# A change to a kernel

A Trainium2 kernel in raw Bass. Each change is traced through the code before it is run; then its result is given, and at the end why.

## The inputs

From the reference program:

~~~python
D_MODEL = 1024
BATCH = 1
SEQ = 1024
DEPTH = 2
CHUNK = 64
N_META = 16
HEAD_DIM = 64
SB_HEADS = D_MODEL // 2 // HEAD_DIM
SWA_Q_HEADS = D_MODEL // 2 // HEAD_DIM
SWA_KV_HEADS = SWA_Q_HEADS // 4
SWA_GROUP = SWA_Q_HEADS // SWA_KV_HEADS
SWA_WINDOW = 128
WINDOW_CHUNKS = SWA_WINDOW // CHUNK
SB_BLOCK = 128
ROPE_THETA = 10000.0
NORM_EPS = 1e-6
SB_WIDTH = SB_HEADS * HEAD_DIM
SWA_Q_WIDTH = SWA_Q_HEADS * HEAD_DIM
SWA_KV_WIDTH = SWA_KV_HEADS * HEAD_DIM
D_MIX = SB_WIDTH + SWA_Q_WIDTH
D_IN = 4 * SB_WIDTH + 2 * SWA_Q_WIDTH + 2 * SWA_KV_WIDTH
kernel_name = "hybrid_stickbreak_swa_sink_meta"
_drawn_inputs = setup_inputs
def setup_inputs(seed: int = 0) -> dict:
    key = jax.random.key(seed)
    ks = jax.random.split(key, 7)
    f32 = jnp.float32
    x = jax.random.normal(ks[0], (BATCH, SEQ, D_MODEL), f32)
    meta_tokens = jax.random.normal(ks[1], (N_META, D_MODEL), f32)
    norm_g = 1.0 + 0.02 * jax.random.normal(ks[2], (DEPTH, D_MODEL), f32)
    w_in = jax.random.normal(ks[3], (DEPTH, D_MODEL, D_IN), f32) * D_MODEL ** -0.5
    w_out = jax.random.normal(ks[4], (DEPTH, D_MIX, D_MODEL), f32) * D_MIX ** -0.5
    sinks = 0.5 * jax.random.normal(ks[5], (DEPTH, SWA_Q_HEADS), f32)
    final_norm_g = 1.0 + 0.02 * jax.random.normal(ks[6], (D_MODEL,), f32)
    return {"x": x, "meta_tokens": meta_tokens, "norm_g": norm_g, "w_in": w_in,
            "w_out": w_out, "sinks": sinks, "final_norm_g": final_norm_g}
def setup_inputs(seed=0):
    import zlib
    import numpy as np
    out = dict(_drawn_inputs(seed))
    spreads = {}
    factors = {'norm_g': 4.528, 'sinks': 64.0, 'final_norm_g': 7.493}
    for name, (base, spread) in spreads.items():
        noise = np.random.default_rng([zlib.crc32(name.encode()), seed]).standard_normal(out[name].shape)
        drawn = base * np.exp(spread * noise) if base else spread * noise
        out[name] = __import__('jax').numpy.asarray(drawn.astype(out[name].dtype))
    for name, factor in factors.items():
        out[name] = (out[name] * factor).astype(out[name].dtype)
    return out
~~~

## The kernel

This version passes the check below. Parts that the changes do not touch are left out, as marked.

~~~python
from contextlib import ExitStack
import numpy as np
import concourse.bass as bass
from concourse import mybir
F32 = mybir.dt.float32
F32R = mybir.dt.float32r
ACT = mybir.ActivationFunctionType
ALU = mybir.AluOpType
AX = mybir.AxisListType
DEPTH, D, SEQ, META = 2, 1024, 1024, 16
L = META + SEQ
HD = 64
PAIRS = 4
KT = D // 128
BLOCKS = 1 + SEQ // 128
DIN = 3328
SCALE = HD ** -0.5
EPS = 1e-6
CHUNKS = [(0, 400), (400, 384), (784, 256)]
IN_TILES = DIN // 128
TILES = IN_TILES + KT
Z_RING, T_RING, PT_RING, O_RING = 2, 2, 5, 2
P_RING, P_SLOT = 3, 688
REST_RING = 3
def q_start(b):
    return 0 if b == 0 else META + 128 * (b - 1)
def n_queries(b):
    return META if b == 0 else 128
# ... lines 29 to 33 left out
    step = -(-nk // (8 * n)) * 8
# ... lines 35 to 42 left out
    for kind, s in (("sq", 0), ("sq", 1), ("sg", 0), ("sg", 1), ("sq", 2), ("sq", 3), ("sg", 2), ("sg", 3)):
# ... lines 44 to 47 left out
WEIGHT = dict(Z=1.0, T=0.6, R=0.0, AV=0.6, AV_rest=0.15, SZ=0.7, SD=0.0, ST=0.4, SAV=1.0, gate=0.0, split=0.0)
OUT_ORDER = [4, 5, 6, 7, 2, 3, 0, 1]
# ... lines 50 to 56 stand in the diff
def unit_chunk(r):
    return 0 if r == META_UNIT else chunk_of(META + 128 * r)
def units_until(hp, c):
# ... lines 60 to 66 stand in the diff
    def sb_unit(p):
        v, q, k, g = (proj(kind, p) for kind in "vqkg")
        v[2].append(("shift_v", p))
# ... lines 70 to 77 stand in the diff
        out = [list(task) for task in tasks] + [[], []]
        for i, task in enumerate(tasks):
# ... lines 80 to 86 left out
    def swa_fill():
# ... lines 88 to 90 left out
        first, second = proj("sg", 0), proj("sg", 1)
        tasks += [first[0], second[0], first[1], first[2], second[1], second[2]]
        for kind, s in (("sq", 2), ("sq", 3), ("sg", 2), ("sg", 3)):
# ... lines 94 to 96 left out
        for step in value:
            waiting.append(step)
        return turn + [waiting.pop(0) for _ in range(len(waiting) - len(value))]
    def sb_attention(p):
        scores = [[("Z", p, b, i) for i in range(len(key_segments(b)))] for b in range(BLOCKS)]
        out = scores[0] + scores[1]
        for b in range(BLOCKS):
# ... lines 104 to 108 left out
                turns = [("T", p, b, 0, tiles), ("T", p, b, 1, tiles)]
                done = [("AV", p, b, tiles, n == 0)] + ([("AV_rest", p, b)] if 4 * n + 4 >= b else [])
                values += [turns[:1], turns[1:] + lagged([], done)]
            ahead = scores[b + 1] if 1 <= b and b + 1 < BLOCKS else []
# ... lines 113 to 126 left out
    def merge(weighted, fill, lead, pace=1.0):
        total, at, n, out = sum(w for w, _ in weighted), 0.0, 0, []
        for w, step in weighted:
            out.append(step)
            at += w
            while n < len(fill) and (n + lead) * total <= at * len(fill) * pace:
                out += fill[n]
                n += 1
        for rest in fill[n:]:
            out += rest
# ... lines 137 to 143 stand in the diff
        steps += merge(sb_attention(p), fill, 0.5)
    steps += window[12] + [("SZ", 0)] + lagged([], []) + window[13] + [("SZ", 1), ("SD", 0)]
    steps += merge(swa_attention(0, HALF), window[14:24], 0.3, PACE[0])
    late = merge(swa_attention(HALF, len(UNITS)), window[24:], 0.3, PACE[1]) + lagged([], [])
    def insert(steps_in, after, by):
        at = max(late.index(step) for step in after) + 1
# ... lines 150 to 156 left out
        for part in range(3):
# ... lines 158 to 160 left out
    for (i, c), before in EARLY_OUTS.items():
# ... lines 162 to 168 left out
    for i, c in outs:
        j = IN_TILES + i
        steps += ([("proj", j, c)] if (i, c) not in EARLY_OUTS else []) + [("add", i, c)] * ((i, c) not in ADDED) + [("square", i, c)]
        waiting_sum.append(("sum", i, c))
        keep = 0 if i == KT - 1 else 1
        while len(waiting_sum) > keep:
            step = waiting_sum.pop(0)
            steps += [step] if step[1] else []
# ... lines 177 to 187 stand in the diff
    pt_left = {}
    proj_read, turn_read, pt_filled = [], [], []
    copies, v_parts = 0, 0
    h_at, sum_at, g_at = {}, {}, {}
    for step in STEPS:
        kind = step[0]
# ... lines 194 to 219 left out
        elif kind in ("T", "ST", "turn_v", "turn_sv"):
# ... lines 221 to 232 left out
        elif kind in ("AV", "AV_rest", "SAV"):
# ... lines 234 to 237 left out
            elif kind == "SAV":
                for part in ("main", "meta"):
                    if ("ST", step[1], part) in pt:
                        pt_left[pt["ST", step[1], part]] = nav
            nav += 1
    totals = dict(proj=np_, z=nz, turn=nt, pt=copies, av=nav)
# ... lines 244 to 249 stand in the diff
    if step_[0] == "T":
        LAST_TURN[step_[1] * BLOCKS + step_[2]] = TURN_AT[step_]
# ... lines 252 to 264 left out
def split_count(c, part, low=False):
# ... lines 266 to 276 left out
SPLIT_ROWS = [slice(0, 2), slice(2, 4), slice(4, 6), slice(6, 8)]
DVE_LINKS = 2 * 3 * (1 + PAIRS) + 5 * len(UNITS) - 2 + PAIRS * BLOCKS
def landed(j):
    return sum(16 * (3 if i >= IN_TILES else 2 if ORDER[i][0] in ("sq", "sg") else 1) for i in range(j % 2, j + 1, 2))
class Tally:
    def __init__(self, sem, per_layer, before=0):
        self.sem, self.per_layer, self.before = sem, per_layer, before
    def at(self, l, k):
        return l * self.per_layer + (self.before + k)
class Chain:
    def __init__(self, eng, sem, per_layer):
        self.eng, self.sem, self.per_layer, self.k, self.l = eng, sem, per_layer, 0, 0
# ... lines 289 to 292 left out
def build(nc, x, meta, params, w_in, w_out, ident_d, rope_d, stick_d, out, h_spill):
    with ExitStack() as ctx:
        def sb(name, shape, dt=F32):
            return ctx.enter_context(nc.sbuf_tensor(name, shape, dt))
        def sem(name):
            return ctx.enter_context(nc.semaphore(name))
        def sb_at(name, shape, offset, dt=F32):
# ... lines 300 to 305 left out
        X, mix = sb_at("X", [128, KT, L], x_base), sb_at("mix", [128, KT, L], mix_base)
        stick_qk = [sb_at("qk_even", [128, 4, L], x_base, F32R), sb_at("qk_odd", [128, 4, L], mix_base + 4 * ROW, F32R)]
        UH, UL = sb("UH", [128, KT, L], F32R), sb("UL", [128, KT, L], F32R)
        w_raw = sb("w_raw", [128, 2, KT, 128])
        WH, WL = sb("WH", [128, 2, KT, 128], F32R), sb("WL", [128, 2, KT, 128], F32R)
        vT = sb("vT", [128, L + 1])
        dvT = sb("dvT", [128, L])
        Vn = sb("Vn", [128, 26, 128])
        PT = sb("PT", [128, PT_RING, 512])
        v_end = sb("v_end", [128, 2, BLOCKS])
        ident, ones = sb("ident", [128, 128]), sb("ones", [128, 128])
        cosT, sinT = sb("cosT", [128, L]), sb("sinT", [128, L])
        stick = sb("stick", [128, 456])
        par = sb("par", [128, 16])
        nsink = sb("nsink", [128, 8])
        eps = sb("eps", [128, 1])
        small = sb("small", [128, P_RING, 24])
        rest_in = sb("rest_in", [32, 2, 2, 32])
        rest_T = sb("rest_T", [128, REST_RING, 64])
        SQ = sb_at("SQ", [128, 4, 2 * L], x_base, F32R)
        SKH, SKL = sb_at("SKH", [128, 16, 80], kv_base, F32R), sb_at("SKL", [128, 16, 80], kv_base + 5120, F32R)
        kv_stage = sb_at("kv_stage", [128, 2, 1280], kv_base)
        P_early, P_late = sb_at("P_early", [128, 2 * L], mix_base + 6 * ROW), sb_at("P_late", [128, 2 * L], x_base)
        psum = ctx.enter_context(nc.psum_tensor("psum", [128, 8, 512], F32))
        banks = [psum[:, i, :] for i in range(8)]
        proj_bank, z_bank, t_bank, o_bank = banks[0:2], psum[:, 2:4, :], banks[4:6], banks[6:8]
        n = PER_LAYER
        ident_in, consts_in = sem("ident_in"), sem("consts_in")
        x_in = [sem(f"x_in{i}") for i in range(BLOCKS)]
        consts_made = sem("consts_made")
        in_turned, in_copied_a, in_copied_v = sem("in_turned"), sem("in_copied_a"), sem("in_copied_v")
        in_squared = sem("in_squared")
        out_turned, out_ready_a, out_ready_v = sem("out_turned"), sem("out_ready_a"), sem("out_ready_v")
        out_stored = sem("out_stored")
# ... lines 340 to 355 stand in the diff
        v_shifted = Tally(sem("v_shifted"), 2 * PAIRS)
        sv_in, raw_in = Tally(sem("sv_in"), 3), Tally(sem("raw_in"), 3 * (1 + PAIRS))
        raw_swapped = [Tally(sem(f"raw_swapped{c}"), 64 * (1 + PAIRS)) for c in range(3)]
        rope_added, rope_high_made, rope_low_made = (
            Tally(sem(s), 3 * (1 + PAIRS)) for s in ("rope_added", "rope_high_made", "rope_low_made"))
        turned = Tally(sem("turned"), n["turn"])
        v_turned = Tally(sem("v_turned"), 3 * PAIRS + 5)
        z_full, z_read = Tally(sem("z_full"), n["z"]), Tally(sem("z_read"), n["z"])
        scanned = [Tally(sem(f"scanned{h}"), SCANS * PAIRS) for h in range(2)]
# ... lines 365 to 376 left out
        def w_parts(l, j):
            raw = w_raw[:, j % 2, :, :]
            if j < IN_TILES:
                kind, _, c = ORDER[j]
                if kind in ("sq", "sg"):
                    return [(raw[:, :, 64 * i:64 * i + 64],
                             w_in[l:l + 1, :, c + 256 * i:c + 256 * i + 64].rearrange("a (k p) n -> p (a k) n", p=128))
                            for i in range(2)]
                return [(raw, w_in[l:l + 1, :, c:c + 128].rearrange("a (k p) n -> p (a k) n", p=128))]
            c = OUT_ORDER[j - IN_TILES] * 128
            w = w_out[l:l + 1, :, c:c + 128]
            return [(raw[:, 0:PAIRS, :], w[:, 0:512, :].rearrange("a (k p) n -> p (a k) n", p=128))] + [
                (raw[64 * i:64 * i + 64, PAIRS:KT, :],
                 w[:, 512 + 256 * i:768 + 256 * i, :].rearrange("a (k p) n -> p (a k) n", p=64)) for i in range(2)]
# ... lines 391 to 418 left out
        def roped(c, e, low):
            first, count = 6 * c, CHUNKS[c][1] // 64
            meta_in = raw_of(0)[:, 0:META]
            tokens = raw_of(c)[:, CHUNKS[c][1] - 64 * count:CHUNKS[c][1]].rearrange("p (n t) -> p n t", t=64)
            if e:
                hp, j = divmod(e - 1, 2)
                to = SQ[:, 2 * hp + low, :]
                meta_part = (meta_in, to[:, META * j:META * j + META])
                part = (tokens, to[:, 32:].rearrange("p (n j t) -> p n j t", j=2, t=64)[:, first:first + count, j, :])
            else:
                to = SKL if low else SKH
                meta_part = (meta_in.unsqueeze(1).to_broadcast([128, 16, META]), to[:, :, 0:META])
                part = (tokens, to[:, first:first + count, META:80])
# ... lines 432 to 441 stand in the diff
            return [mix[:, 0, 0:D], mix[:, 1, 0:D], mix[:, 2, 0:D], vT[:, 1:1 + D], kv_stage[:, 0, 0:D],
                    kv_stage[:, 1, 0:D], cosT[:, 0:D], sinT[:, 0:D]][b - 1]
        def staged_out(i):
            return w_raw[:, i, :, :].rearrange("p k n -> p (k n)") if i < 2 else X[:, i, 0:D]
        def out_bank(i, half):
            return banks[(0, 4, 6)[i % 3] + half]
        block = ctx.enter_context(nc.Block())
        @block.sync
        def _(sp):
# ... lines 451 to 467 stand in the diff
                    sp.wait_ge(raw_in.sem, raw_in.at(l, 3 * e + c + 1))
                    if e == 0:
                        sp.wait_ge(turned.sem, turned.at(l, TURN_AT["turn_sv", 4] + 1))
# ... lines 471 to 490 left out
            for i in range(BLOCKS - 1):
# ... lines 492 to 494 left out
                sp.dma_start(out[128 * i:128 * (i + 1), :], staged_out(i)).then_inc(out_stored, 16)
            sp.wait_ge(out_stored, 16 * (BLOCKS - 1))
        @block.tensor
        def _(pe):
            def norm(l, c, ahead):
                pe.wait_ge(summed.sem, summed.at(l, SUM_AT[KT - 1, c] + (ahead - 1) * len(SUM_AT)))
                if c == 2:
                    pe.wait_ge(refined.sem, refined.at(l, 2))
# ... lines 503 to 529 stand in the diff
                    if use >= T_RING:
                        name, k = TURN_READ[use - T_RING]
                        pe.wait_ge(readers[name].sem, readers[name].at(l, k))
                    return t_bank[use % T_RING]
                def project(step):
# ... lines 535 to 562 stand in the diff
                    pe.wait_ge(v_shifted.sem, v_shifted.at(l, 2 * p + 2))
                    bank = turn_slot(TURN_AT[step])
                    if part == 2:
                        ins = pe.transpose(bank[0:32, 0:128], dvT[:, tile_start(8):L], ident[:])
# ... lines 567 to 571 left out
                def turn_sv(step):
                    part = step[1]
                    pe.wait_ge(sv_in.sem, sv_in.at(l, 3))
                    bank = turn_slot(TURN_AT[step])
# ... lines 576 to 614 left out
                    slots = [PT_AT["T", p, b, h, tiles] for h in range(2)]
# ... lines 616 to 669 left out
                def window_values(step):
# ... lines 671 to 677 left out
                    width = 32 if r == META_UNIT else 256
                    ins = pe.matmul(o[:, 0:width], Vn[0:48, V_META, :], PT[0:48, meta_slot % PT_RING, 0:width],
                                    start=True, stop=(r == META_UNIT))
                    if r != META_UNIT:
                        main_slot = PT_AT["ST", n_unit, "main"]
                        for u in range(2):
                            for g in range(2):
                                at = 256 * u + 128 * g
                                ins = pe.matmul(o[64 * g:64 * g + 64, 128 * u:128 * u + 128],
# ... lines 687 to 696 stand in the diff
                        turn_v(step)
# ... lines 698 to 728 left out
        def _(act):
            def root(l, c, ahead):
                act.wait_ge(norm_full.sem, norm_full.at(l, c + 1 + 3 * ahead))
                if c:
# ... lines 733 to 763 stand in the diff
                    if i == c == 0:
                        act.wait_ge(ml_made.sem, ml_made.at(l, 12))
                        act.dma_start(par[:], params[l + 1:l + 2, :, :].rearrange("a p n -> p (a n)"))\
                            .then_inc(par_in.sem, 16)
                    act.wait_ge(h_ready.sem, h_ready.at(l, H_AT[i, c]))
                    t = OUT_ORDER[i]
                    act.activation(mix[:, t, chunk_uses(c)], X[:, t, chunk_uses(c)], ACT.Square).then_inc(squared.sem, 1)
                def project(step):
# ... lines 772 to 775 left out
                    use, width = PROJ_AT[step], CHUNKS[c][1]
                    src = proj_bank[use % 2][:, 0:width]
                    act.wait_ge(proj_full.sem, proj_full.at(l, use + 1))
                    if kind == "v":
                        if c == 0 and p > 0:
                            act.wait_ge(v_shifted.sem, v_shifted.at(l, 2 * p))
# ... lines 782 to 788 stand in the diff
                        act.activation(stick_qk[p % 2][:, 0, chunk_uses(c)], src, ACT.Copy).then_inc(qh_made.sem, 1)
                    elif kind == "k":
# ... lines 791 to 794 left out
                        act.activation(stick_qk[p % 2][:, 2, chunk_uses(c)], src, ACT.Copy).then_inc(kh_made.sem, 1)
# ... lines 796 to 881 left out
                def window_scores(step):
# ... lines 883 to 887 left out
                    low, diff, total = (unit_numbers(n_unit, i) for i in (1, 2, 3))
                    act.activation(by_unit(diff, n_unit), by_unit(diff, n_unit), ACT.Exp).then_inc(sink_exp.sem, 1)
                    for g in range(2):
                        for u in range(units):
                            k, a = 2 * g + u, 64 if u == UNITS[n_unit][1] == 0 else 0
                            ins = act.activation(window_weights(n_unit)[:, k, a:w],
                                                 z_bank[0:nq, g, 144 * u + a:144 * u + w], ACT.Exp,
                                                 bias=low[:, k:k + 1], scale=SCALE, accum_out=total[:, k:k + 1])
                        ins.then_inc(z_read.sem, 1)
                def split(step):
                    _, c, part = step
                    act.wait_ge(proj_full.sem, proj_full.at(l, PROJ_AT["proj", IN_TILES - 1, c] + 1))
                    if part < 2:
                        act.wait_ge(o_done.sem, o_done.at(l, PAIRS * BLOCKS))
                    elif part == 2:
                        act.wait_ge(o_done.sem, o_done.at(l, PAIRS * BLOCKS + units_until(0, c)))
                    else:
# ... lines 905 to 916 stand in the diff
                        project(step)
# ... lines 918 to 938 left out
            for i in range(BLOCKS - 1):
                if i == 2:
                    act.wait_ge(u_scaled.sem, u_scaled.at(DEPTH, 3 * KT))
                for half in range(2 if i < OUT_BY_ACT else 1):
                    act.wait_ge(out_turned, 2 * i + half + 1)
                    act.activation(staged_out(i)[:, 512 * half:512 * half + 512], out_bank(i, half)[:, :], ACT.Copy)\
                        .then_inc(out_ready_a, 1)
        @block.vector
        def _(dve):
# ... lines 948 to 958 stand in the diff
                    dve.wait_ge(par_in.sem, par_in.at(l, 16 + 16 * ahead))
                    dve.tensor_scalar(nsink[:], par[:, 8:16], -1.0, None, ALU.mult).then_inc(refined.sem, 1)
                dve.wait_ge(rooted.sem, rooted.at(l, c + 1 + 3 * ahead))
                total = z_bank[:, c % 2, 0:width]
                r, t, y = PT[:, 0, 0:width], PT[:, 1, 0:width], PT[:, 2, 0:width]
                k = 1 + 3 * c + refined.per_layer * ahead
                dve.scalar_tensor_tensor(out=t, in0=total, scalar=D * EPS, in1=r, op0=ALU.add, op1=ALU.mult)\
                    .then_inc(refined.sem, 1)
                dve.wait_ge(refined.sem, refined.at(l, k + 1))
                dve.scalar_tensor_tensor(out=t, in0=t, scalar=-0.5 * D ** 0.5, in1=r, op0=ALU.mult, op1=ALU.mult)\
                    .then_inc(refined.sem, 1)
                dve.wait_ge(refined.sem, refined.at(l, k + 2))
# ... lines 971 to 1008 stand in the diff
                link = chain.link
                def split_w(j):
# ... lines 1011 to 1019 stand in the diff
                                          ALU.subtract).then_inc(wl_made.sem, 1)
                def sum_squares(step):
                    _, i, c = step
                    dve.wait_ge(squared.sem, squared.at(l, H_AT[i, c]))
# ... lines 1024 to 1037 left out
                def project(step):
# ... lines 1039 to 1041 left out
                    use, width = PROJ_AT[step], CHUNKS[c][1]
# ... lines 1043 to 1159 left out
                def window_out(step):
# ... lines 1161 to 1165 left out
                    rows = slice(PAIRS + 2 * hp, PAIRS + 2 * hp + 2)
                    if r == META_UNIT:
                        o, to = o_bank[g % O_RING][:, 0:32].rearrange("p (j t) -> p j t", j=2), mix[:, rows, 0:META]
                    else:
                        a = META + 128 * r
                        o = o_bank[g % O_RING][:, 0:256].rearrange("p (u j t) -> p j u t", u=2, j=2)
                        to = mix[:, rows, a:a + 128].rearrange("p j (u t) -> p j u t", u=2)
# ... lines 1173 to 1176 left out
                def gate_window(c):
# ... lines 1178 to 1180 left out
                    dve.tensor_tensor(o, o, X[:, 2:4, chunk_uses(c)], ALU.mult).then_inc(gated.sem, 1)
                def split_low(step):
                    _, c, part = step
                    dve.wait_ge(mh_made.sem, mh_made.at(l, split_count(c, part)))
# ... lines 1185 to 1198 stand in the diff
                        project(step)
                    elif kind == "shift_v":
                        shift_v(step[1])
                    elif kind == "add":
# ... lines 1203 to 1219 left out
                    elif kind == "split_low":
                        split_low(step)
# ... lines 1222 to 1252 stand in the diff
    half = HD // 2
    inv = np.power(np.float32(10000.0), -np.arange(half, dtype=np.float32) / np.float32(half)).astype(np.float32)
    ang = (np.arange(L, dtype=np.float32)[None, :] * inv[:, None]).astype(np.float32)
    rope_tables = np.stack([np.tile(np.cos(ang), (4, 1)), np.tile(np.concatenate([-np.sin(ang), np.sin(ang)]), (2, 1))]).astype(np.float32)
    ident = np.eye(128, dtype=np.float32)
    stick = np.zeros((128, 456), np.float32)
# ... lines 1259 to 1282 left out
~~~

## The check

Each version is built for the chip and then run in the instruction-level simulator with its race detector on. The run must end, and the outputs must be finite and agree with the reference within bounds. A version can fail by a data race, a semaphore race, a deadlock, NaN or inf, wrong values, a read of memory that it has not written, or a refusal by the build. The simulator fills memory that was never written with NaN and refuses most reads of bytes that still belong to an earlier tile. The race detector takes semaphore waits and drains, with what follows from them, as order. Queue order serves between TensorE's matmuls and transposes, except in the row-tile case below; on another engine it does not order a compute instruction's write after an earlier compute instruction's read, whatever the distance. It also counts as data races, when nothing orders them, two engines on one PSUM bank and 32-partition quadrant, reads included; two matmuls from different row tiles of one tiling mode into one bank and quadrant; and two Pool instructions in which different Q7 cores both read or both write the same 16 partitions, the cores being counted from each operand's start partition. A wait on an engine's compute instruction covers its earlier compute instructions. Most reads of SBUF or PSUM bytes last written under another tensor's name are refused, padding included.

## Change 1, to the kernel above

~~~diff
--- before.py
+++ after.py
@@ -50,7 +50,6 @@
 EARLY_OUTS = {(0, 0): ("SAV", 14), (1, 0): ("ST", 17, "main"), (0, 1): ("SAV", 17)}
 ADDED = [(0, 0), (1, 0)]
 PACE = 1.25, 1.25
-WL_BY_DVE = range(2, 34)
 META_UNIT = 8
 UNITS = [(hp, r) for hp in range(2) for r in (0, META_UNIT, 1, 2, 3, 4, 5, 6, 7)]
 HALF = len(UNITS) // 2
@@ -60,7 +59,29 @@
     return 1 + max(n for n, (h, r) in enumerate(UNITS) if h == hp and unit_chunk(r) == c)
 def rope_tile(kind, s):
     return 0 if kind == "sk" else 1 + s
-def layer_steps():
+def norm_pieces(c, ahead):
+    sc, hi, lo = ([(kind, c, part, ahead) for part in range(4)] for kind in ("scale", "high", "low"))
+    return sc[:2] + hi[:1] + lo[:1] + sc[2:3] + hi[1:2] + lo[1:2] + sc[3:] + hi[2:3] + lo[2:3] + hi[3:] + lo[3:]
+IN_GROUPS = [(0, 4), (4, 9)]
+def start_steps(proj_of):
+    T, S, C = ([(kind, b) for b in range(BLOCKS)] for kind in ("in_turn", "in_square", "in_copy"))
+    c0, c1, c2 = (norm_pieces(c, 0) for c in range(3))
+    v, g = proj_of("v", 0), proj_of("g", 0)
+    steps = [S[0], T[0], C[0], S[1], T[1], C[1], S[2], T[2], C[2], ("split_w", 0), S[3], T[3]]
+    steps += [("in_root", 0), ("in_refine", 0), ("in_diag", 0), ("in_row", 0), C[3], T[4], T[5]]
+    spread = {c0[0]: [S[4]], c0[2]: [S[5]], c0[5]: [S[6]], c0[8]: [S[7]], c0[10]: [S[8]]}
+    for step in c0:
+        steps += [step] + spread.get(step, [])
+    steps += [C[4], C[5], ("in_root", 1), ("in_refine", 1), ("in_diag", 1), ("split_w", 1)] + v[0]
+    steps += [T[6], ("in_row", 1), T[7], C[6], T[8]]
+    spread = {c1[1]: [C[7]], c1[6]: [C[8], ("in_diag", 2), ("in_row", 2)]}
+    for step in c1:
+        steps += [step] + spread.get(step, [])
+        if step == c1[0]:
+            steps += g[0]
+    steps += v[1] + c2[:4] + g[1] + c2[4:] + v[2] + g[2]
+    return steps
+def layer_steps(first):
     def proj(kind, p):
         j = TILE_OF[kind, p]
         return [[("proj", j, c)] for c in range(2)] + [[("proj", j, 2)] + ([("split_w", j + 2)] if j + 2 < TILES else [])]
@@ -70,8 +91,9 @@
         q[0].append(("turn_v", p, 0))
         q[1] += [("turn_v", p, 1), ("turn_v", p, 2)]
         if p == 0:
-            start = [("norm", 1, 0), ("high", 1, 0), ("low", 1, 0)] + v[0] + [("norm", 2, 0)] + g[0]
-            start += [("high", 2, 0), ("low", 2, 0)]
+            if first:
+                return [start_steps(lambda kind, p: {"v": v, "g": g}[kind])] + q + k
+            start = [("norm", 1, 0)] + norm_pieces(1, 0) + v[0] + [("norm", 2, 0)] + g[0] + norm_pieces(2, 0)
             return [start, v[1] + g[1], v[2] + g[2]] + q + k
         return v + q + k + g
     def delayed(tasks):
@@ -137,7 +159,7 @@
         return out
     waiting = []
     flat = lambda tasks: [step for task in tasks for step in task]
-    steps = [("split_w", 0), ("split_w", 1)] + flat(sb_unit(0))
+    steps = [("split_w", 0), ("split_w", 1)] * (not first) + flat(sb_unit(0))
     window = swa_fill()
     for p in range(PAIRS):
         fill = sb_unit(p + 1) if p + 1 < PAIRS else window[:12]
@@ -177,11 +199,12 @@
         if c == 2 and j + 2 < TILES:
             steps.append(("split_w", j + 2))
         if (i, c) == (KT - 2, 1):
-            steps += [("norm", 0, 1), ("high", 0, 1)]
+            steps += [("norm", 0, 1)] + norm_pieces(0, 1)[:5]
         if (i, c) == (KT - 1, 1):
-            steps.append(("low", 0, 1))
+            steps += norm_pieces(0, 1)[5:]
     return steps
-STEPS = layer_steps()
+LAYER_STEPS = [layer_steps(l == 0) for l in range(DEPTH)]
+STEPS = LAYER_STEPS[-1]
 def ring_uses():
     proj, z, turn, pt, av = {}, {}, {}, {}, {}
     np_, nz, nt, npt, nav = 0, 0, 0, 0, 0
@@ -244,6 +267,7 @@
     return proj, z, turn, pt, av, pt_left, proj_read, turn_read, pt_filled, h_at, sum_at, g_at, totals
 (PROJ_AT, Z_AT, TURN_AT, PT_AT, AV_AT, PT_LEFT, PROJ_READ, TURN_READ, PT_FILLED, H_AT, SUM_AT, G_AT,
  PER_LAYER) = ring_uses()
+IN_BLOCKS = [(0, 4), (4, 7), (7, 9)]
 LAST_BLOCK = [max(b for b in range(BLOCKS) if q_start(b) < a + width) for a, width in CHUNKS]
 LAST_TURN = {}
 for step_ in STEPS:
@@ -340,16 +364,17 @@
         par_in = Tally(sem("par_in"), 16)
         w_landed = [Tally(sem(f"w_landed{i}"), landed(TILES - 2 + i)) for i in range(2)]
         wh_made = Tally(sem("wh_made"), TILES)
-        wl_made = Tally(sem("wl_made"), TILES, 2)
-        h_ready = Tally(sem("h_ready"), KT * 3, KT * 3)
+        wl_made = Tally(sem("wl_made"), TILES)
+        h_ready = Tally(sem("h_ready"), KT * 3)
         spilled = Tally(sem("spilled"), 16 * KT)
         h_back = [Tally(sem(f"h_back{t}"), 16) for t in range(KT)]
         proj_full = Tally(sem("proj_full"), n["proj"])
-        squared, summed = Tally(sem("squared"), 3 * KT), Tally(sem("summed"), len(SUM_AT), len(SUM_AT))
-        norm_full, rooted = Tally(sem("norm_full"), 3), Tally(sem("rooted"), 3)
-        refined = Tally(sem("refined"), 1 + 3 * 3)
+        squared, summed = Tally(sem("squared"), 3 * KT), Tally(sem("summed"), len(SUM_AT))
+        norm_full, rooted = Tally(sem("norm_full"), 3, -3), Tally(sem("rooted"), 3, -3)
+        refined = Tally(sem("refined"), 1 + 3 * 3, -(1 + 3 * 3))
+        in_rooted, in_refined, in_diag, in_row = sem("in_rooted"), sem("in_refined"), sem("in_diag"), sem("in_row")
         u_scaled = Tally(sem("u_scaled"), 3 * KT)
-        uh_made, ul_made_v, ul_made_g = Tally(sem("uh_made"), 6), Tally(sem("ul_made_v"), 3), Tally(sem("ul_made_g"), 3)
+        uh_made, ul_made = Tally(sem("uh_made"), 12), Tally(sem("ul_made"), 12)
         qh_made, kh_made = Tally(sem("qh_made"), 3 * PAIRS), Tally(sem("kh_made"), 3 * PAIRS)
         q_in, k_in, v_in = (Tally(sem(s), 3 * PAIRS) for s in ("q_in", "k_in", "v_in"))
         g_act, g_in = (Tally(sem(s), 6 * PAIRS) for s in ("g_act", "g_in"))
@@ -432,10 +457,13 @@
             return [part] if c else [meta_part, part]
         def chunk_uses(c):
             return slice(CHUNKS[c][0], CHUNKS[c][0] + CHUNKS[c][1])
-        def squared_chunk(c):
-            if c:
-                return mix[:, :, chunk_uses(c)]
-            return Vn[:, :, :].rearrange("p a d -> p (a d)")[:, 0:KT * CHUNKS[0][1]].rearrange("p (k n) -> p k n", k=KT)
+        def in_bank(use):
+            return banks[4 + use % 4]
+        def in_numbers(i):
+            return small[:, i // 2, 9 * (i % 2):9 * (i % 2) + BLOCKS]
+        def in_diagonal(c):
+            first, last = IN_BLOCKS[c]
+            return PT[:, c, 0:128 * (last - first)].rearrange("p (b n) -> p b n", n=128)
         def staged_in(b):
             if b == 0:
                 return PT[0:META, 3:5, :].rearrange("p a n -> p (a n)")
@@ -451,17 +479,25 @@
             sp.dma_start(ident[:], ident_d).then_inc(ident_in, 16)
             for b in range(BLOCKS):
                 sp.dma_start(staged_in(b), x[128 * (b - 1):128 * b, :] if b else meta).then_inc(x_in[b], 16)
+                if b in (2, 3):
+                    for to, source in w_parts(0, b - 2):
+                        sp.dma_start(to, source).then_inc(w_landed[b - 2].sem, 16)
             for l in range(DEPTH):
                 def load(j):
                     sp.wait_ge(wl_made.sem, wl_made.at(l, j - 1))
                     for to, source in w_parts(l, j):
                         sp.dma_start(to, source).then_inc(w_landed[j % 2].sem, 16)
                 def spill(i):
-                    sp.wait_ge(h_ready.sem, h_ready.at(l, H_AT[i, 2] - KT * 3))
+                    if l == 0:
+                        sp.wait_ge(in_copied_a, BLOCKS)
+                        sp.wait_ge(in_copied_v, BLOCKS)
+                    else:
+                        sp.wait_ge(h_ready.sem, h_ready.at(l - 1, H_AT[i, 2]))
                     t = OUT_ORDER[i]
                     sp.dma_start(h_spill[:, t, :], X[:, t, :]).then_inc(spilled.sem, 16)
-                for j in range(2):
-                    load(j)
+                if l:
+                    for j in range(2):
+                        load(j)
                 for i in range(KT):
                     spill(i)
                 def swap(e, c):
@@ -503,27 +539,34 @@
                 pe.matmul(z_bank[:, c % 2, 0:CHUNKS[c][1]], ones[:], dvT[:, chunk_uses(c)],
                           start=True, stop=True).then_inc(norm_full.sem, 1)
             pe.wait_ge(ident_in, 16)
-            for b in range(BLOCKS):
+            def in_turn(b):
                 pe.wait_ge(x_in[b], 16)
                 nq = n_queries(b)
                 for half in range(2):
                     use = 2 * b + half
-                    if use >= 2:
-                        pe.wait_ge(in_copied_a if use % 2 == 0 else in_copied_v, use // 2)
+                    if use >= 4:
+                        pe.wait_ge(in_copied_a if half == 0 else in_copied_v, b - 1)
                     for i in range(4):
                         t = 4 * half + i
-                        ins = pe.transpose(t_bank[use % 2][:, i * nq:(i + 1) * nq],
+                        ins = pe.transpose(in_bank(use)[:, i * nq:(i + 1) * nq],
                                            staged_in(b)[:, 128 * t:128 * t + 128], ident[0:nq, 0:nq])
                     ins.then_inc(in_turned, 1)
-                if b == LAST_BLOCK[0] + 2:
-                    pe.wait_ge(consts_made, 3)
-                    norm(0, 0, 0)
+            def in_rows(c):
+                pe.wait_ge(in_diag, c + 1)
+                if c == 2:
+                    pe.wait_ge(u_scaled.sem, u_scaled.at(0, KT))
+                first, last = IN_BLOCKS[c]
+                for b in range(first, last):
+                    nq, a = n_queries(b), q_start(b) - CHUNKS[c][0]
+                    ins = pe.matmul(z_bank[:, c % 2, a:a + nq], ones[0:nq, :], in_diagonal(c)[0:nq, b - first, 0:nq],
+                                    start=True, stop=True)
+                ins.then_inc(in_row, 1)
             for l in range(DEPTH):
                 def proj_slot(use):
                     if use >= 2:
                         name, k = PROJ_READ[use - 2]
                         pe.wait_ge(readers[name].sem, readers[name].at(l, k))
-                    else:
+                    elif l:
                         pe.wait_ge(h_ready.sem, h_ready.at(l, 0))
                     return proj_bank[use % 2]
                 def turn_slot(use):
@@ -535,28 +578,20 @@
                     _, j, c = step
                     if c == 0:
                         pe.wait_ge(wh_made.sem, wh_made.at(l, j + 1))
-                    if j == 0:
-                        pe.wait_ge(ul_made_v.sem, ul_made_v.at(l, c + 1))
-                        pe.wait_ge(ul_made_g.sem, ul_made_g.at(l, c + 1))
-                        pe.wait_ge(uh_made.sem, uh_made.at(l, 2 * (c + 1)))
                     bank = proj_slot(PROJ_AT[step])
                     width = CHUNKS[c][1]
                     if j == IN_TILES:
                         pe.wait_ge(ml_made.sem, ml_made.at(l, max(split_count(c, part, True) for part in range(4))))
                     for k in range(KT):
+                        if j == 0 and k % 2 == 0:
+                            pe.wait_ge(ul_made.sem, ul_made.at(l, 4 * c + k // 2 + 1))
                         for u in (UH, UL):
                             pe.matmul(bank[:, 0:width], WH[:, j % 2, k, :], u[:, k, chunk_uses(c)],
                                       start=(k == 0 and u is UH), stop=False)
-                        if k == 0 and c == 0 and j:
+                        if k == 0 and c == 0:
                             pe.wait_ge(wl_made.sem, wl_made.at(l, j + 1))
-                        if c or j:
-                            ins = pe.matmul(bank[:, 0:width], WL[:, j % 2, k, :], UH[:, k, chunk_uses(c)],
-                                            start=False, stop=(k == KT - 1))
-                    if c == j == 0:
-                        pe.wait_ge(wl_made.sem, wl_made.at(l, 1))
-                        for k in range(KT):
-                            ins = pe.matmul(bank[:, 0:width], WL[:, 0, k, :], UH[:, k, chunk_uses(0)],
-                                            start=False, stop=(k == KT - 1))
+                        ins = pe.matmul(bank[:, 0:width], WL[:, j % 2, k, :], UH[:, k, chunk_uses(c)],
+                                        start=False, stop=(k == KT - 1))
                     ins.then_inc(proj_full.sem, 1)
                 def turn_v(step):
                     _, p, part = step
@@ -687,10 +722,14 @@
                                                 Vn[:, value_slot(2 * r + u), 64 * g:64 * g + 64],
                                                 PT[:, main_slot % PT_RING, at:at + 128], start=False, stop=(u == 1))
                     ins.then_inc(av_done.sem, 1)
-                for step in STEPS:
+                for step in LAYER_STEPS[l]:
                     kind = step[0]
                     if kind == "norm":
                         norm(l, step[1], step[2])
+                    elif kind == "in_turn":
+                        in_turn(step[1])
+                    elif kind == "in_row":
+                        in_rows(step[1])
                     elif kind == "proj":
                         project(step)
                     elif kind == "turn_v":
@@ -733,31 +772,34 @@
                     act.wait_ge(refined.sem, refined.at(l, 1 + 3 * c))
                 act.activation(PT[:, 0, 0:CHUNKS[c][1]], z_bank[:, c % 2, 0:CHUNKS[c][1]], ACT.Abs_reciprocal_sqrt,
                                bias=eps[:, 0:1]).then_inc(rooted.sem, 1)
-            def high(l, c, ahead):
-                for i in range(2):
-                    act.wait_ge(u_scaled.sem, u_scaled.at(l, KT * (c + 3 * ahead) + 4 * (i + 1)))
-                    act.activation(UH[:, 4 * i:4 * i + 4, chunk_uses(c)], mix[:, 4 * i:4 * i + 4, chunk_uses(c)],
-                                   ACT.Copy).then_inc(uh_made.sem, 1)
+            def high(l, c, part, ahead):
+                if l + ahead == DEPTH:
+                    return
+                act.wait_ge(u_scaled.sem, u_scaled.at(l, KT * (c + 3 * ahead) + 2 * (part + 1)))
+                rows = SPLIT_ROWS[part]
+                act.activation(UH[:, rows, chunk_uses(c)], mix[:, rows, chunk_uses(c)], ACT.Copy).then_inc(uh_made.sem, 1)
             act.dma_start(par[:], params[0]).then_inc(par_in.sem, 16)
-            act.wait_ge(consts_made, 3)
-            for use in range(0, 2 * BLOCKS, 2):
-                b, nq = use // 2, n_queries(use // 2)
-                act.wait_ge(in_turned, use + 1)
+            act.wait_ge(consts_made, 4)
+            def in_square(b):
+                act.wait_ge(x_in[b], 16)
+                nq = n_queries(b)
+                act.activation(Vn[0:nq, 0:8, :].rearrange("p a d -> p (a d)"), staged_in(b)[:, 0:D], ACT.Square,
+                               accum_out=in_numbers(0)[0:nq, b:b + 1]).then_inc(in_squared, 1)
+            def in_root(group):
+                first, last = IN_GROUPS[group]
+                act.wait_ge(in_squared, last)
+                act.activation(in_numbers(1)[:, first:last], in_numbers(0)[:, first:last], ACT.Abs_reciprocal_sqrt,
+                               bias=eps[:, 0:1]).then_inc(in_rooted, 1)
+            def in_copy(b):
+                nq = n_queries(b)
+                act.wait_ge(in_turned, 2 * b + 1)
                 act.activation(X[:, 0:4, q_start(b):q_start(b) + nq],
-                               t_bank[0][:, 0:4 * nq].rearrange("p (t q) -> p t q", t=4), ACT.Copy)\
+                               in_bank(2 * b)[:, 0:4 * nq].rearrange("p (t q) -> p t q", t=4), ACT.Copy)\
                     .then_inc(in_copied_a, 1)
-                if b == LAST_BLOCK[0] + 2:
-                    root(0, 0, 0)
-                if b == LAST_BLOCK[0] + 3:
-                    high(0, 0, 0)
-                if b in LAST_BLOCK:
-                    c = LAST_BLOCK.index(b)
-                    act.wait_ge(in_copied_a, b + 1)
-                    act.wait_ge(in_copied_v, b + 1)
-                    act.activation(squared_chunk(c), X[:, :, chunk_uses(c)], ACT.Square).then_inc(in_squared, 1)
-            act.wait_ge(in_turned, 2 * BLOCKS)
-            for table, source in ((stick, stick_d), (cosT, rope_d[0]), (sinT, rope_d[1])):
-                act.dma_start(table[:], source).then_inc(consts_in, 16)
+                if b == BLOCKS - 1:
+                    act.wait_ge(in_turned, 2 * BLOCKS)
+                    for table, source in ((stick, stick_d), (cosT, rope_d[0]), (sinT, rope_d[1])):
+                        act.dma_start(table[:], source).then_inc(consts_in, 16)
             for l in range(DEPTH):
                 def square(step):
                     _, i, c = step
@@ -782,7 +824,7 @@
                         ins = act.activation(vT[:, 1 + CHUNKS[c][0]:1 + CHUNKS[c][0] + width], src, ACT.Copy)
                         ins.then_inc(v_in.sem, 1)
                     elif kind == "q":
-                        if j == 1:
+                        if p == 0:
                             act.wait_ge(spilled.sem, spilled.at(l, 16 * KT))
                         elif p >= 2:
                             act.wait_ge(z_full.sem, z_full.at(l, Z_AT["Z", p - 1, 0, 0]))
@@ -905,12 +947,18 @@
                         act.wait_ge(gated.sem, gated.at(l, c + 1))
                     rows = SPLIT_ROWS[part]
                     act.activation(UH[:, rows, chunk_uses(c)], mix[:, rows, chunk_uses(c)], ACT.Copy).then_inc(mh_made.sem, 1)
-                for step in STEPS:
+                for step in LAYER_STEPS[l]:
                     kind = step[0]
                     if kind == "norm":
                         root(l, step[1], step[2])
+                    elif kind == "in_square":
+                        in_square(step[1])
+                    elif kind == "in_root":
+                        in_root(step[1])
+                    elif kind == "in_copy":
+                        in_copy(step[1])
                     elif kind == "high":
-                        high(l, step[1], step[2])
+                        high(l, *step[1:])
                     elif kind == "square":
                         square(step)
                     elif kind == "proj":
@@ -948,11 +996,13 @@
             dve.memset(ones[:], 1.0).then_inc(consts_made, 1)
             dve.memset(vT[:, 0:1], 0.0).then_inc(consts_made, 1)
             dve.memset(eps[:], D * EPS).then_inc(consts_made, 1)
+            dve.memset(in_numbers(0), 1.0).then_inc(consts_made, 1)
             dve.memset(v_end[:, :, 0:1], 0.0)
             dve.memset(rest_in[:], 0.0)
             dve.memset(rest_T[:], 0.0)
             dve.wait_ge(ident_in, 16)
             dve.memset(Vn[:, V_META, :], 0.0)
+            dve.memset(Vn[:, 8:18:9, :], 0.0)
             def norm(l, c, ahead):
                 width = CHUNKS[c][1]
                 if c == 0:
@@ -971,38 +1021,53 @@
                 dve.scalar_tensor_tensor(out=y, in0=t, scalar=1.5 * D ** 0.5, in1=r, op0=ALU.add, op1=ALU.mult)\
                     .then_inc(refined.sem, 1)
                 dve.wait_ge(refined.sem, refined.at(l, k + 3))
-                for k in range(KT):
+            def scale(l, c, part, ahead):
+                y = PT[:, 2, 0:CHUNKS[c][1]]
+                if l + ahead == 0:
+                    dve.wait_ge(in_row, c + 1)
+                    if part == 0:
+                        dve.wait_ge(in_copied_a, IN_BLOCKS[c][1])
+                        dve.wait_ge(in_copied_v, IN_BLOCKS[c][1])
+                    y = z_bank[:, c % 2, 0:CHUNKS[c][1]]
+                for k in range(2 * part, 2 * part + 2):
                     dve.scalar_tensor_tensor(out=mix[:, k, chunk_uses(c)], in0=X[:, k, chunk_uses(c)],
                                              scalar=par[:, k:k + 1], in1=y, op0=ALU.mult, op1=ALU.mult)\
                         .then_inc(u_scaled.sem, 1)
-            def low(l, c, ahead):
-                dve.wait_ge(uh_made.sem, uh_made.at(l, 2 * (c + 1) + 6 * ahead))
-                dve.wait_ge(u_scaled.sem, u_scaled.at(l, KT * (c + 1 + 3 * ahead)))
-                dve.tensor_tensor(UL[:, 4:8, chunk_uses(c)], mix[:, 4:8, chunk_uses(c)],
-                                  UH[:, 4:8, chunk_uses(c)].bitcast(F32), ALU.subtract).then_inc(ul_made_v.sem, 1)
-            def sum_input(c):
-                dve.wait_ge(in_squared, c + 1)
-                dve.tensor_reduce(dvT[:, chunk_uses(c)], squared_chunk(c).rearrange("p k n -> p n k"), AX.X, ALU.add)\
-                    .then_inc(summed.sem, SUM_AT[KT - 1, c] - (SUM_AT[KT - 1, c - 1] if c else 0))
-            for use in range(1, 2 * BLOCKS, 2):
-                b, nq = use // 2, n_queries(use // 2)
-                dve.wait_ge(in_turned, use + 1)
+            def low(l, c, part, ahead):
+                if l + ahead == DEPTH:
+                    return
+                dve.wait_ge(uh_made.sem, uh_made.at(l, 4 * c + part + 1 + 12 * ahead))
+                dve.wait_ge(u_scaled.sem, u_scaled.at(l, KT * (c + 3 * ahead) + 2 * (part + 1)))
+                rows = SPLIT_ROWS[part]
+                dve.tensor_tensor(UL[:, rows, chunk_uses(c)], mix[:, rows, chunk_uses(c)],
+                                  UH[:, rows, chunk_uses(c)].bitcast(F32), ALU.subtract).then_inc(ul_made.sem, 1)
+            def in_copy(b):
+                nq = n_queries(b)
+                dve.wait_ge(in_turned, 2 * b + 2)
                 dve.tensor_copy(X[:, 4:8, q_start(b):q_start(b) + nq],
-                                t_bank[1][:, 0:4 * nq].rearrange("p (t q) -> p t q", t=4)).then_inc(in_copied_v, 1)
-                if b == LAST_BLOCK[0] + 1:
-                    sum_input(0)
-                if b == LAST_BLOCK[0] + 2:
-                    dve.wait_ge(in_copied_a, LAST_BLOCK[0] + 1)
-                    dve.wait_ge(in_copied_v, LAST_BLOCK[0] + 1)
-                    norm(0, 0, 0)
-                if b == LAST_BLOCK[0] + 3:
-                    low(0, 0, 0)
-            sum_input(1)
-            dve.memset(Vn[:, 8:18:9, :], 0.0)
-            dve.wait_ge(in_copied_a, BLOCKS)
-            dve.wait_ge(in_copied_v, BLOCKS)
-            dve.memset(small[0:1, 0, 0:1], 0.0).then_inc(h_ready.sem, KT * 3)
-            sum_input(2)
+                                in_bank(2 * b + 1)[:, 0:4 * nq].rearrange("p (t q) -> p t q", t=4)).then_inc(in_copied_v, 1)
+            def in_refine(group):
+                first, last = IN_GROUPS[group]
+                total, r, t, y = (in_numbers(i)[:, first:last] for i in range(4))
+                if group == 0:
+                    dve.wait_ge(par_in.sem, 16)
+                    dve.tensor_scalar(nsink[:], par[:, 8:16], -1.0, None, ALU.mult).then_inc(in_refined, 1)
+                dve.wait_ge(in_rooted, group + 1)
+                k = 1 + 3 * group
+                dve.scalar_tensor_tensor(out=t, in0=total, scalar=D * EPS, in1=r, op0=ALU.add, op1=ALU.mult)\
+                    .then_inc(in_refined, 1)
+                dve.wait_ge(in_refined, k + 1)
+                dve.scalar_tensor_tensor(out=t, in0=t, scalar=-0.5 * D ** 0.5, in1=r, op0=ALU.mult, op1=ALU.mult)\
+                    .then_inc(in_refined, 1)
+                dve.wait_ge(in_refined, k + 2)
+                dve.scalar_tensor_tensor(out=y, in0=t, scalar=1.5 * D ** 0.5, in1=r, op0=ALU.add, op1=ALU.mult)\
+                    .then_inc(in_refined, 1)
+            def in_diagonals(c):
+                first, last = IN_BLOCKS[c]
+                dve.wait_ge(in_refined, 4 if c == 0 else 7)
+                shape = [128, last - first, 128]
+                dve.tensor_tensor(in_diagonal(c), ident[:, :].unsqueeze(1).to_broadcast(shape),
+                                  in_numbers(3)[:, first:last].unsqueeze(2).to_broadcast(shape), ALU.mult).then_inc(in_diag, 1)
             for l in range(DEPTH):
                 chain = Chain(dve, dve_order, DVE_LINKS)
                 chain.l = l
@@ -1011,9 +1076,10 @@
                     dve.wait_ge(w_landed[j % 2].sem, w_landed[j % 2].at(l, landed(j)))
                     if j >= 2:
                         dve.wait_ge(proj_full.sem, proj_full.at(l, PROJ_AT["proj", j - 2, 2] + 1))
-                    dve.wait_ge(wl_made.sem, wl_made.at(l, j - 1))
+                    if l or j >= 2:
+                        dve.wait_ge(wl_made.sem, wl_made.at(l, j - 1))
                     dve.tensor_copy(WH[:, j % 2, :, :], w_raw[:, j % 2, :, :]).then_inc(wh_made.sem, 1)
-                    if j in WL_BY_DVE:
+                    if l or j:
                         dve.wait_ge(wh_made.sem, wh_made.at(l, j + 1))
                         dve.wait_ge(wl_made.sem, wl_made.at(l, j))
                         dve.tensor_tensor(WL[:, j % 2, :, :], w_raw[:, j % 2, :, :], WH[:, j % 2, :, :].bitcast(F32),
@@ -1185,14 +1251,22 @@
                     rows = SPLIT_ROWS[part]
                     dve.tensor_tensor(UL[:, rows, chunk_uses(c)], mix[:, rows, chunk_uses(c)],
                                       UH[:, rows, chunk_uses(c)].bitcast(F32), ALU.subtract).then_inc(ml_made.sem, 1)
-                for step in STEPS:
+                for step in LAYER_STEPS[l]:
                     kind = step[0]
                     if kind == "split_w":
                         split_w(step[1])
                     elif kind == "norm":
                         norm(l, step[1], step[2])
+                    elif kind == "in_copy":
+                        in_copy(step[1])
+                    elif kind == "in_refine":
+                        in_refine(step[1])
+                    elif kind == "in_diag":
+                        in_diagonals(step[1])
+                    elif kind == "scale":
+                        scale(l, *step[1:])
                     elif kind == "low":
-                        low(l, step[1], step[2])
+                        low(l, *step[1:])
                     elif kind == "sum":
                         sum_squares(step)
                     elif kind == "proj":
@@ -1222,31 +1296,20 @@
                     elif kind == "rope_low":
                         rope_low(step)
                 assert chain.k == DVE_LINKS, f"dve links {chain.k}"
-            norm(DEPTH, 1, 0)
-            norm(DEPTH, 2, 0)
+            for c in (1, 2):
+                norm(DEPTH, c, 0)
+                for part in range(4):
+                    scale(DEPTH, c, part, 0)
             dve.wait_ge(u_scaled.sem, u_scaled.at(DEPTH, 3 * KT))
             for i in range(OUT_BY_ACT, BLOCKS - 1):
                 dve.wait_ge(out_turned, 2 * i + 2)
                 dve.tensor_copy(staged_out(i)[:, 512:1024], out_bank(i, 1)[:, :]).then_inc(out_ready_v, 1)
         @block.gpsimd
         def _(pool):
-            pool.memset(small[:, 1, 0:1], 0.0).then_inc(wl_made.sem, 2)
-            def low(l, c, ahead):
-                pool.wait_ge(uh_made.sem, uh_made.at(l, 2 * c + 1 + 6 * ahead))
-                pool.wait_ge(u_scaled.sem, u_scaled.at(l, KT * (c + 3 * ahead) + 4))
-                pool.tensor_tensor(UL[:, 0:4, chunk_uses(c)], mix[:, 0:4, chunk_uses(c)],
-                                   UH[:, 0:4, chunk_uses(c)].bitcast(F32), ALU.subtract).then_inc(ul_made_g.sem, 1)
-            low(0, 0, 0)
-            for l in range(DEPTH):
-                for step in STEPS:
-                    if step[0] == "low":
-                        low(l, step[1], step[2])
-                    elif step[0] == "split_w" and step[1] not in WL_BY_DVE:
-                        j = step[1]
-                        pool.wait_ge(wh_made.sem, wh_made.at(l, j + 1))
-                        pool.wait_ge(w_landed[j % 2].sem, w_landed[j % 2].at(l, landed(j)))
-                        pool.tensor_tensor(WL[:, j % 2, :, :], w_raw[:, j % 2, :, :],
-                                           WH[:, j % 2, :, :].bitcast(F32), ALU.subtract).then_inc(wl_made.sem, 1)
+            pool.wait_ge(wh_made.sem, 1)
+            pool.wait_ge(w_landed[0].sem, landed(0))
+            pool.tensor_tensor(WL[:, 0, :, :], w_raw[:, 0, :, :], WH[:, 0, :, :].bitcast(F32), ALU.subtract)\
+                .then_inc(wl_made.sem, 1)
 def kernel(x, meta_tokens, norm_g, w_in, w_out, sinks, final_norm_g):
     import concourse.bacc as bacc
     from concourse.bass_utils import run_bass_kernel_spmd
~~~

### Trace

1. The hunks, in order.
- Constants: `WL_BY_DVE` goes. `norm_pieces`, `IN_GROUPS` and `start_steps` come, and `layer_steps(first)` gives layer 0 its own opening. `IN_BLOCKS` is new.
- Tallies: `wl_made`, `h_ready` and `summed` lose their offsets. `norm_full` and `rooted` get -3, `refined` -10. `uh_made` and `ul_made` count 12. New semaphores are `in_rooted`, `in_refined`, `in_diag`, `in_row`.
- Views: `in_bank` (banks 4..7), `in_numbers` (in `small`), `in_diagonal` (PT slots 0..2).
- SP: tiles 0 and 1 load among the x loads; spill waits change.
- PE: `in_turn`, `in_rows`, `project` waits.
- ACT: `in_square`, `in_root`, `in_copy`, quarter `high`, `p == 0` for spilled.
- DVE: fourth counted memset, `scale`, quarter `low`, `in_refine`, `in_diagonals`, `split_w`.
- Pool: only WL of tile 0 in layer 0.

2. Block and chunk arithmetic. Blocks start at 0, 16, 144, 272, 400, 528, 656, 784, 912. Chunks start at 0, 400, 784. So (0,4), (4,7), (7,9) cover them exactly, and chunk 0 needs 4*128 = 512 columns of a PT slot. `staged_in(0)` is PT slots 3 and 4, so it stays clear of the diagonals.

3. `in_numbers`: i=0 is small[:,0,0:9], 1 is [:,0,9:18], 2 is [:,1,0:9], 3 is [:,1,9:18], all disjoint. Does `in_root(0)` read unwritten rows 16..127 of column 0? `dve.memset(in_numbers(0), 1.0)` is the fourth `consts_made`, and ACT waits for 4 before its first square. Columns 1..8 are filled by full 128-row squares. Closed.

4. Norm numbers. `in_refined` counts 1+3 = 4 for group 0 and 7 for group 1. In group 1 k=4, so the waits are 5 and 6, and `in_diagonals` waits 4 or 7. Each same-engine read after write has its wait. The value is sqrt(D)*r*(1.5-0.5*(S+D*eps)*r*r), as in `norm`. `ones.T @ diag(y)` gives y_n on all 128 partitions. For the meta block K=16 and only [0:16, 0:16] of the diagonal is read, so the 1.0 filler rows do not enter.

5. Do the several `start=True` matmuls of `in_rows` damage each other in one bank? The Trainium skill's PSUM page says that `first_mm` clears bits and not data, and these are single-matmul groups on disjoint columns. The columns survive. Chunk 0 uses bank 2, chunk 1 bank 3, and chunk 2 bank 2 again after `u_scaled` >= 8, which is all eight chunk-0 scales. No bank meets a reader.

6. Transposes. Uses 0..3 go to banks 4..7 freely. Use 4 (b=2, half 0) waits `in_copied_a` >= 1, the copy of block 0 from bank 4. Use 17 (b=8) waits `in_copied_v` >= 7, block 6, use 13, bank 5. The counts match. ACT waits 2b+1, DVE 2b+2.

7. Does `scale` chunk 0 overwrite staged x in mix rows 0..2? It waits `in_row` >= 1 and both copy counts >= 4, so transposes 1..3 are done. `in_row` follows `in_diag`, `in_rooted` 1 and `in_squared` 4, so squares 1..3 are done too. Closed by those waits.

8. vT holds staged block 4 and ACT later writes it with v chunk 0. PE did `in_turn(4)` before that projection. ACT's own square of block 4 stands between scale part 0 and high part 0. High increments `uh_made`, then comes `ul_made`, then `proj_full`, which ACT waits for. The write after read has a semaphore path.

9. cosT and sinT hold blocks 7 and 8. The table DMAs are in `in_copy(8)`, after `in_turned` 18. Are ACT's squares 7 and 8 finished? `in_root(1)` waited `in_squared` >= 9 earlier on ACT. Closed.

10. Deadlock walk.
- PE: T0..T3, row 0, T4, T5, v c0, T6, row 1, T7, T8, g c0, row 2, v c1, g c1, v c2, g c2.
- DVE: copies 0..2, split 0, refine 0, diag 0, copy 3, chunk 0, copies 4, 5, refine 1, diag 1, split 1, v, copy 6, chunk 1 part 0, g, then part 1, copy 7, on to copy 8 and diag 2.
- Row 0 needs diag 0, which lies before copy 3. T6 needs copies of block 4, which need only T4. Row 1 needs diag 1, before T6's results are asked for. T8 needs copy 6, which needs T6 only.
- ACT's squares 4..8 are spread through chunk 0 and themselves wait only on `x_in`. All x loads are issued by SP ahead of its first wait. Chunk 2's scale needs row 3 and copies 9, both issued earlier. No cycle appears.

11. Weights. SP loads tiles 0 and 1 unwaited into fresh slots. Pool waits `wh_made` 1 and `landed(0)` = 16 and increments `wl_made` to 1. DVE at j=1 waits `wl_made` >= 1 before its own increment, so the two incrementing engines are ordered. `load(2)` waits 1, by which time slot 0's readers are done. In layer 1, `load(0)` waits 34-1 = 33, tile 32. Fits.

12. Quarter counts. Layer 0 gives `uh_made` 12, plus 4 ahead, and layer 1 gives chunks 1 and 2, total 24. Layer 1 part 0 of chunk 0 is at(0, 13) = at(1, 1). `project` waits 4c+k//2+1 for rows 2*(k//2) and the next, matching `SPLIT_ROWS`. At l=1 with ahead 1, `high` and `low` both return, while `scale` still runs. `u_scaled` ends at 24+24+8+16 = 72 = at(2, 24).

13. Tally offsets. Layer 0 ahead: `norm_full.at(0, 4)` is 1. `refined.at(1, 2)` is 2: the nsink increment plus the first pass of chunk 0, the last reader of bank 2, before norm chunk 2 writes it. `summed.at(1, S-len)` is layer 0's S. The spill at l=1 waits `h_ready.at(0, H)`. All consistent.

14. Ring tables come from layer 1's steps but serve layer 0. Projection order is v0, g0, v1, g1, v2, g2 in both, with splits 2 and 3 and shift_v inside v[2] and g[2]. The q and k tasks follow unchanged. The rings agree.

15. Dropping `h_ready` at layer 0: does q of pair 0 overwrite X early? ACT now waits `spilled` 128. The spill waits both copy counts at 9, and PE had waited `ul_made` 12, which follows every scale's read of X. The first turn and score writes to banks 2..5 also come after those.

16. Vn: squares write slots 0..7 and memsets touch 8, 17 and V_META. The former squares view spanned 0..24, beside V_META. Repeated ACT writes to slots 0..7 have no reader between; ScalarE is strict FIFO by the Trainium skill's PSUM page. Lines assigning later value slots are left out, but those writes follow `in_rooted` 2.

17. The forecast is a pass. The riskiest new access is `scale` writing mix over staged x and reading z_bank, closed by `dve.wait_ge(in_row, c + 1)` with the copy waits. The remaining doubt is in omitted lines that might use the re-based tallies.

Verdict before the run: it passes the check (chance of passing: 83 in 100).

### Result

The version failed with a data race.

~~~text
RaceCondition: Single-core race (core 0)
WRITE(Vn) without proper synchronization with prior op WRITE(Vn) which is Activation instruction #2, but this WRITE is only synchronized with Activation instructions through #0.
Prior Instruction I-10213 : ACT Activation wait:S[x_in0]>=16 out=[dt.float32@Vn_set:[[3328, 16], [1, 1024]], dt.float32@small_set:[[72, 16], [1, 1]]] in=[dt.float32@PT_set+1536:[[2560, 16], [1, 1024]], 0, 1, 0] func=ActivationFunctionType.Square  update:S[in_squared]++1
Current Instruction I-10217 : ACT Activation wait:S[x_in1]>=16 out=[dt.float32@Vn_set:[[3328, 128], [1, 1024]], dt.float32@small_set+1:[[72, 128], [1, 1]]] in=[dt.float32@mix_50_set:[[8320, 128], [1, 1024]], 0, 1, 0] func=ActivationFunctionType.Square  update:S[in_squared]++1
~~~

## Trying a fix

The message names two ACT squares. I-10213 is `in_square(0)`: it waits `x_in0` and writes 16 partitions of `Vn`. I-10217 is `in_square(1)`: it waits `x_in1` and writes 128 partitions of the same 1024 elements, `Vn[0:nq, 0:8, :]`. Activation #2 is the earlier write, while the later one is ordered only through #0. The change sends all nine squares to this scratch with a wait on `x_in[b]` alone. Step 16 cleared these writes by queue order, which the check does not take as order on ACT. With this one scratch, the repair must order square b after square b-1. Each square already increments `in_squared`, so a wait for b before square b supplies this for all nine. Separate scratch would need eight free slots per block. `in_root`, `in_refine` and `in_diagonals` already carry their waits.

~~~diff
--- before.py
+++ after.py
@@ -783,4 +783,5 @@
             def in_square(b):
                 act.wait_ge(x_in[b], 16)
+                act.wait_ge(in_squared, b)
                 nq = n_queries(b)
                 act.activation(Vn[0:nq, 0:8, :].rearrange("p a d -> p (a d)"), staged_in(b)[:, 0:D], ACT.Square,
~~~

Before square b, exactly b squares have been issued on ACT, each adding one, so the wait for b covers every earlier write of the scratch and cannot deadlock. Block 0 waits for 0. No count or space changes, and `in_root` still sees 4 and 9. The accumulator columns are disjoint. The remaining risk is a second fault hidden by this early stop, likely in the left-out lines that use the re-based tallies or the shared ring tables. Chance of passing: 80 in 100.

The patched version passed the check.

The run confirms that the missing order between the nine squares was the fault and that the left-out lines hold no further one that the check reports; the patched version was not run on a chip. The patch cures it: each square's write now waits for the one before. It gives up the overlap of successive squares and no other part of the change. The forecast's guess at left-out lines met nothing. No other printed place needs mending.

## Why change 1 failed

The rule that decides the case is the check's own: outside TensorE a write after an earlier write on one engine needs a semaphore path or a drain, and queue order gives none.

The earlier kernel wrote chunk 0's squares into Vn once and the others into separate mix columns.

On a chip the overlap looks harmless (not run). The printed code never reads these squares. The useful sums go to separate columns `b:b + 1`, and `in_root` waits for them. The skill calls ScalarE's queue strict FIFO, which the checker does not accept as order.

The trace in hindsight. Step 16 had the faulty lines and closed them wrongly: "Repeated ACT writes to slots 0..7 have no reader between; ScalarE is strict FIFO". Dead data is still a write. `start_steps` prints `S[0], T[0], C[0], S[1]`, and the only waits on that path are `x_in` and `in_turned`. `in_root(0)` first waits on `in_squared` after S[3], so no two successive squares of blocks 0 to 3 were ordered. Only S[3] came after S[0], because C[2] waits on the transposes of block 2, which wait on `in_copied_a` >= 1.

Step 10 also says that the block 4 copies "need only T4". In the step order C[4] follows all of `c0` on ACT and DVE, so it needs row 0 and the chunk 0 splits as well. Its "copy 6, which needs T6 only" is too short as well: C[6] follows `v[0]` in the step order, so on ACT it also needs the projection v c0. No cycle results, because PE issues row 0 before T4 and v c0 before T6. The recounts in steps 4, 6, 11, 12 and 13 hold.

To carry over. When repeated instructions on an engine other than TensorE write a discarded output to one scratch operand, check that operand for write after write. Under this checker two such writes to the same bytes need a semaphore path or a drain between them, which an existing wait may already supply, or else separate slots.
